# A change to a kernel

A Trainium2 kernel in raw Bass. Each change is traced through the code before it is run; then its result is given, and at the end why.

## The inputs

From the reference program:

~~~python
D_MODEL = 1024
BATCH = 1
SEQ = 128
DEPTH = 1
DEC_BATCH = 1
DEC_SEQ = 1024
PAST_LEN = 128
GRID_W = 64
D_MIX = D_MODEL
HEAD_DIM = 64
ATTN_WIDTH = D_MIX // 2
HYENA_WIDTH = D_MIX - ATTN_WIDTH
N_HEADS = ATTN_WIDTH // HEAD_DIM
N_KV_HEADS = 2
GQA_GROUP = N_HEADS // N_KV_HEADS
HY_GROUP_DIM = 64
HY_GROUPS = HYENA_WIDTH // HY_GROUP_DIM
ROPE_THETA = 10000.0
ROPE_FREQS = HEAD_DIM // 4
Q_BLOCK = 128
HY_ORDER = 2
HY_SHORT = 3
HY_DIRS = 2
HY_BANDS = 16
HY_POS_DIM = 1 + 2 * HY_BANDS
HY_FILTER_HIDDEN = 64
HY_DECAY_MIN = 3.0
HY_DECAY_MAX = 15.0
N_GROUPS = 4
EXPERTS_PER_GROUP = 8
N_EXPERTS = N_GROUPS * EXPERTS_PER_GROUP
TOP_K_INNER = 2
EXPERT_FF = D_MODEL // 4
Q_DIM = N_HEADS * HEAD_DIM
KV_DIM = N_KV_HEADS * HEAD_DIM
IN_WIDTH = Q_DIM + 2 * KV_DIM + (HY_ORDER + 1) * HYENA_WIDTH
DEEPNORM_ALPHA = (2.0 * DEPTH) ** 0.25
DEEPNORM_BETA = (8.0 * DEPTH) ** -0.25
EPS = 1e-6
kernel_name = 'hybrid_gqa_hyena_hmoe_diffusion_step'
~~~

The reference program's inputs, by name, type and shape:

~~~text
x_prompt: float32 [1, 128, 1024]
x_sample: float32 [1, 1024, 1024]
c: float32 [1, 1024]
cache_k: float32 [1, 1, 128, 2, 64]
cache_v: float32 [1, 1, 128, 2, 64]
c_ctx: float32 [1024]
w_mod: float32 [1, 1024, 6144]
b_mod: float32 [1, 6144]
w_in: float32 [1, 1024, 2304]
q_gain: float32 [1, 64]
k_gain: float32 [1, 64]
attn_out_gain: float32 [1, 512]
hy_short_w: float32 [1, 3, 1536]
hy_short_b: float32 [1, 1536]
hy_f_w1: float32 [1, 33, 64]
hy_f_b1: float32 [1, 64]
hy_f_w2: float32 [1, 64, 64]
hy_f_b2: float32 [1, 64]
hy_f_w3: float32 [1, 64, 2048]
hy_freq: float32 [1, 64]
hy_decay: float32 [1, 2048]
hy_skip: float32 [1, 2, 512]
hy_out_gain: float32 [1, 512]
w_out: float32 [1, 1024, 1024]
ln1_g: float32 [1, 1024]
ln1_b: float32 [1, 1024]
router_grp_w: float32 [1, 1024, 4]
router_grp_b: float32 [1, 4]
router_exp_w: float32 [1, 1024, 32]
router_exp_b: float32 [1, 32]
exp_w_gate: float32 [1, 32, 1024, 256]
exp_w_up: float32 [1, 32, 1024, 256]
exp_w_down: float32 [1, 32, 256, 1024]
ln2_g: float32 [1, 1024]
ln2_b: float32 [1, 1024]
~~~

## The kernel

This version passes the check below. Parts that the changes do not touch are left out, as marked.

~~~python
from contextlib import ExitStack
import concourse.bass as bass
import numpy as np
from concourse import mybir
ALU = mybir.AluOpType
ACT = mybir.ActivationFunctionType
AX = mybir.AxisListType
F32 = mybir.dt.float32
F32R = mybir.dt.float32r
I32 = mybir.dt.int32
P = 128
D = 1024
KT = D // P
LAT = 1024
CTX = 128
NLAT = LAT // P
NTILE = NLAT + 1
T = LAT + CTX
HEADS, KV, HD = 8, 2, 64
GQA = HEADS // KV
QKVW = (HEADS + 2 * KV) * HD
HW = 512
# ... lines 23 to 28 left out
HALF = HW // 2
# ... lines 30 to 34 left out
NEXP, EPG, NGRP = 32, 8, 4
FF = 256
ROUTE_W = NGRP + NEXP
MAX_BLOCKS = 50
MORE_BLOCKS = MAX_BLOCKS - NEXP
NO_ROW = 65536
ALPHA = 2.0 ** 0.25
EPS = 1e-6
# ... lines 43 to 49 left out
RSQRT_SEED = float(0x5F3759DF)
# ... lines 51 to 53 left out
def fourier_matrices():
# ... lines 55 to 57 left out
    for k1 in range(NCLS):
        ang = 2 * np.pi * ((p * (k1 + 16 * q)) % (2 * LAT)) / (2 * LAT)
        forward += [np.cos(ang), np.sin(ang), -np.sin(ang)]
        scale = (1.0 if k1 in (0, 8) else 2.0) / (2 * LAT)
# ... lines 62 to 86 left out
def small_tables():
    eye, one = np.eye(P), np.ones((P, P))
    upper = np.triu(np.ones((P, P)), 1)
# ... lines 90 to 92 left out
class Columns:
    count = 0
    def __init__(self, nc, start, end, dt=F32):
        self.nc, self.at, self.end, self.dt = nc, start, end, dt
    def take(self, width, pattern=None, rows=P, **sizes):
        assert self.at + width <= self.end, (self.at, width, self.end)
        Columns.count += 1
        with ExitStack() as place:
            if self.at:
                place.enter_context(self.nc.sbuf_tensor(f"before{Columns.count}", [P, self.at], F32))
            tensor = place.enter_context(self.nc.sbuf_tensor(f"buffer{Columns.count}", [P, width], self.dt))
        self.at += -(-width // 16) * 16
        ap = tensor[0:rows, :]
        return ap.rearrange(pattern, **sizes) if pattern else ap
def build(nc, I, O):
    ctx = ExitStack()
    with ctx:
        SB_COLS = 53200
        PS = ctx.enter_context(nc.psum_tensor("PS", [P, 8 * 512], F32))
        def bank(b, width=512, rows=P, at=0):
            return PS[0:rows, 512 * b + at:512 * b + at + width]
# ... lines 114 to 118 left out
        y_d = dram("expert_outputs", [2 * T + 4 * P, D])
        sems = {}
        def sem(name):
            if name not in sems:
                sems[name] = ctx.enter_context(nc.semaphore(name))
            return sems[name]
        keep = Columns(nc, 0, 4096)
        tables = keep.take(4 * P + 32)
        ident, ones, upper, row128 = (tables[:, P * i:P * (i + 1)] for i in range(4))
# ... lines 128 to 139 left out
        route_bias = keep.take(ROUTE_W)
# ... lines 141 to 153 left out
        stat = keep.take(3 * 144, "p (a n) -> p a n", a=3)
        logits = keep.take(NTILE * ROUTE_W, "p (t e) -> p t e", t=NTILE)
        slot_token = keep.take(MAX_BLOCKS).bitcast(I32)
        control = keep.take(64, rows=1).bitcast(I32)
# ... lines 158 to 165 stand in the diff
        no_token = decay[:, 66:67]
# ... lines 167 to 170 left out
        MATS0, WR0, TOP0 = 4096, 12032, 27392
# ... lines 172 to 219 left out
        mix_sq = low.take(2 * HW, "p (s c) -> p s c", s=2)
# ... lines 221 to 228 left out
        route_w = gates.take(KT * ROUTE_W, "p (k n) -> p k n", k=KT)
        x1 = Columns(nc, MATS0, TOP0).take(NTILE * D, "p (t n) -> p t n", t=NTILE)
        KT0, SPLIT0 = MATS0 + HEADS * T, MATS0 + HEADS * T + 4 * 10 * P
        low = Columns(nc, KT0, SPLIT0)
        sh2, sc2 = ([low.take(D) for _ in range(2)] for _ in range(2))
        ln1_b = low.take(D)
        low = Columns(nc, SPLIT0, TOP0)
        g1 = [low.take(D) for _ in range(2)]
        ln1_g = low.take(D)
        g2 = [low.take(D) for _ in range(2)]
        resid = low.take(D)
        xnorm = low.take(D)
        h2Tt = low.take(KT * P, "p (k n) -> p k n", k=KT)
        low = Columns(nc, TOP0, U0)
        mixT = low.take(2 * 4 * P, "p (r k n) -> p r k n", r=2, k=4)
        xres = low.take(2 * D, "p (r n) -> p r n", r=2)
        h2buf = low.take(2 * D, "p (r n) -> p r n", r=2)
# ... lines 246 to 277 left out
        row_gain = ex.take(D)
        ex = Columns(nc, TOP0, U0)
        ybuf = ex.take(2 * D, "p (r n) -> p r n", r=2)
        hT = ex.take(2 * 2 * P, "p (r s n) -> p r s n", r=2, s=2)
        gate_act = ex.take(2 * 2 * P, "p (r s n) -> p r s n", r=2, s=2)
        ln2_g, ln2_b = (ex.take(D) for _ in range(2))
# ... lines 284 to 296 stand in the diff
        FILTER_PART = {1: 1, 3: 1, 5: 1, 7: 1, 0: 2, 8: 2, 4: 2}
        SPEC_ITEMS = [(part, cls) for cls in (*range(NCLS, NCLS + CCLS), 1, 3, 5, 7, 0, 8, 4, 2, 6) for part in range(2)]
# ... lines 299 to 330 left out
        PAIRS = NTILE * HEADS // 2
# ... lines 332 to 338 stand in the diff
        SCALE_AT = {8 * t + 15: t for t in range(NLAT - 1)}
# ... lines 340 to 343 left out
        def _(sp):
            def load(dst, src, s, **kw):
                return sp.dma_start(dst, src, **kw).then_inc(sem(s), 16)
# ... lines 347 to 367 left out
            for c in range(4, COND_CHUNKS):
                sp.wait_ge(sem("parts_product"), c - 3)
# ... lines 370 to 373 left out
            for c in range(2):
                sp.wait_ge(sem("parts_product"), 5 + c)
# ... lines 376 to 379 left out
            sp.wait_ge(sem("window_ready"), NTILE)
            load_decay(1)
            sp.wait_ge(sem("window_ready"), 2 * NTILE)
            load_decay(2)
            sp.wait_ge(sem("qkv_product"), NTILE)
            load_w_in(2)
            sp.wait_ge(sem("window_ready"), 3 * NTILE)
            load_decay(3)
            sp.wait_ge(sem("qkv_product"), 2 * NTILE)
            load_w_in(QKV_CHUNKS)
            sp.wait_ge(sem("tiles_transformed"), 3 * PASSES)
            load(rot, I["rot"], "rot_loaded")
            for c in range(COND_CHUNKS, MOD_CHUNKS):
                f, i = divmod(2 * (c - COND_CHUNKS), 3)
                if i < 2 and f % 2 == 0 and f // 2 + 1 < HY_CHUNKS:
                    if f == 0:
                        sp.wait_ge(sem("qkv_product"), QKV_CHUNKS * NTILE)
                    else:
                        sp.wait_ge(sem("feature_product"), f)
                    load_w_in(QKV_CHUNKS + f // 2 + 1)
                if c == COND_CHUNKS:
                    sp.wait_ge(sem("taps_ready"), PASSES * NTILE)
                else:
                    sp.wait_ge(sem("parts_product"), c)
                load_w_mod(c)
            for r in range(3):
                sp.wait_ge(rs["spec"][r], SPEC_STORED[r])
            sp.wait_ge(sem("parts_product"), MOD_CHUNKS)
            load(mats[:, WAY_MATS:, :], I["mats"][:, WAY_MATS:, :], "mats_loaded")
            for r in range(2):
                sp.wait_ge(sem(f"mod_stored{r}"), 16 * ((MOD_CHUNKS - COND_CHUNKS) // 2))
            sp.wait_ge(sem("tokens_product"), 3 * FEATS)
            for q in range(2 * (NCLS + CCLS)):
                if q >= 2:
                    sp.wait_ge(sem("w_ready"), q - 1)
# ... lines 415 to 417 left out
            sp.wait_ge(sem("hyena_done"), 1)
# ... lines 419 to 426 left out
            sp.wait_ge(sem("out_stored"), 32)
            sp.wait_ge(sem("scores_ready"), len(ATT))
# ... lines 429 to 432 left out
            sp.wait_ge(sem("attn_product"), PAIRS)
# ... lines 434 to 436 left out
            x_tok = I["x_tok"].rearrange("(t p) n -> t p n", p=P)
# ... lines 438 to 441 left out
            def load_gate_up(s, e):
                for g, name in enumerate(("exp_w_gate", "exp_w_up")):
                    load(w_gu[:, s, g, :, :].rearrange("p k f -> p (k f)"),
                         I[name][e, :, :].rearrange("e (p k) f -> p (e k f)", k=KT), f"we_loaded{s}")
# ... lines 446 to 454 stand in the diff
                    load_down(1, slice(0, 1))
                sp.wait_ge(sem("h2_ready"), t + 1)
                load(h2_d[P * t:P * (t + 1), :], h2buf[:, t % 2, :], f"h2_stored{t % 2}")
            sp.wait_ge(sem("control_ready"), 1)
            pairs = sp.value_load(control[0:1, 60:61], min_val=1, max_val=(MAX_BLOCKS - 1) // 2)
            with sp.Fori(0, pairs) as i:
                for u in range(2):
                    e = sp.value_load(control[0:1, bass.ds(2 * i + u + 1, 1)], min_val=0, max_val=NEXP - 1)
                    sp.wait_ge(sem("up_product"), 2 * i + u + 1)
                    load_gate_up(u, bass.ds(e, 1))
                    e = sp.value_load(control[0:1, bass.ds(2 * i + u + 1, 1)], min_val=0, max_val=NEXP - 1)
                    sp.wait_ge(sem("block_done"), 2 * i + u + 1)
# ... lines 467 to 487 stand in the diff
            pool.memset(w3[HID:P, :], 0.0).then_inc(sem("cleared"), 1)
# ... lines 489 to 514 left out
            linked = [0]
            def link(ins):
                linked[0] += 1
                ins.then_inc(sem("pool_step"), 1)
# ... lines 519 to 526 stand in the diff
                pool.wait_ge(sem("sums_copied"), t + 1)
                link(pool.tensor_tensor(v[:, 0:8], tmp[:, 0:8], stat[:, 2, 16:24], ALU.add))
                if t:
                    pool.wait_ge(sem("scales_spread"), t)
                link(pool.tensor_scalar(r.bitcast(I32), v.bitcast(I32), -0.5, RSQRT_SEED, ALU.mult, ALU.add))
                for scale in (1.0, 2.0, 16.0):
                    link(pool.tensor_tensor(tmp, r, r, ALU.mult))
                    link(pool.tensor_tensor(tmp, tmp, v, ALU.mult))
                    link(pool.tensor_scalar(tmp, tmp, -3.0 * scale * scale, None, ALU.add))
                    link(pool.tensor_tensor(r, r, tmp, ALU.mult))
                link(pool.tensor_scalar(r, r, -1.0 / 8192, None, ALU.mult))
                pool.sem_inc(sem("scales_ready"), 1)
                x = U[0][:, t, :].rearrange("p (g d) -> p g d", g=8)
                pool.tensor_tensor(x, x, r[:, 8:16].unsqueeze(2).broadcast_to([P, 8, HD]), ALU.mult).then_inc(sem("mix_normed"), 1)
# ... lines 541 to 564 stand in the diff
            pool.memset(ybuf.rearrange("p r n -> p (r n)"), 0.0).then_inc(sem("cleared"), 1)
            pool.wait_ge(sem("cleared"), 4)
            pool.wait_ge(sem("h2_stored0"), 16 * 5)
            pool.wait_ge(sem("h2_stored1"), 16 * 4)
            last_token, last_row = pool.to_reg(T - 1), pool.to_reg(2 * T + 4 * P - 1)
            def gather_rows(s, b, count):
                pool.tensor_copy(token_col[:, s:s + 1], slot_token[:, b]).then_inc(sem("token_col_ready"), 1)
                pool.wait_ge(sem("token_col_ready"), count)
                pool.sem_inc(sem("rows_moving"), 1)
# ... lines 574 to 577 left out
            def send_rows(s, rows):
                pool.sem_inc(sem("rows_moving"), 1)
# ... lines 580 to 583 left out
            def scatter_rows(s, b, count):
                pool.wait_ge(sem("y_ready_to_send"), count)
# ... lines 586 to 596 left out
            pairs = pool.value_load(control[0:1, 60:61], min_val=1, max_val=(MAX_BLOCKS - 1) // 2)
# ... lines 598 to 604 left out
            for u in range(2):
                pool.tensor_copy(token_col[:, 4 + u:5 + u], slot_row[:, bass.ds(2 * pairs + u, 1)]).then_inc(sem("last_cols_ready"), 1)
            pool.wait_ge(sem("y_ready_to_send"), 2 * pairs + 2)
            pool.wait_ge(sem("last_cols_ready"), 2)
# ... lines 609 to 621 stand in the diff
            def own(ins):
                steps[0] += 1
                ins.then_inc(sem("act_step"), 1)
                act.wait_ge(sem("act_step"), steps[0])
# ... lines 626 to 645 left out
            def window(p, j):
# ... lines 647 to 649 left out
                act.activation(win[:, n % 2, :], decay, ACT.Exp, scale=ntime[:, j:j + 1]).then_inc(sem("window_ready"), 1)
            def square(p, j):
# ... lines 652 to 655 left out
                act.activation(sq[n % 2], hbuf[:, j, :, :].rearrange("p d c -> p (d c)"), ACT.Square).then_inc(sem("square_ready"), 1)
            def copy_spectrum(p, i):
# ... lines 658 to 664 left out
                act.dma_start(spec_d[o, cls, part, :, HALF * half:HALF * (half + 1)], spec_out[:, m % 3, :]).then_inc(
# ... lines 666 to 688 left out
            def modulate(k, t0, t1):
                c = int(t0 == LAT)
                act.activation(xT[:, k, t0:t1], xT[:, k, t0:t1], ACT.Identity, bias=mod_col[:, c, 0, k:k + 1],
                               scale=mod_col[:, c, 1, k:k + 1]).then_inc(sem("hT_ready"), 1)
# ... lines 693 to 761 left out
            for o in range(2):
                for idx, k in enumerate(CLS_ORDER):
                    act.wait_ge(sem("inverse_product"), 11 * o + idx + 1)
                    b = 4 + 2 * ((NCLS * o + idx) % 2)
                    if k in (0, 8):
                        ins = act.copy(AF_h[:, k, :], bank(b))
                    else:
                        ins = act.copy(AF_h[:, k:k + 9:8, :], PS[:, 512 * b:512 * (b + 2)].rearrange("p (i c) -> p i c", i=2))
                    ins.then_inc(sem("inverse_copied"), 1)
# ... lines 771 to 779 left out
            def exponent(i):
# ... lines 781 to 783 left out
                act.activation(probs[:, i % 2, 0:n], probs[:, i % 2, 0:n], ACT.Exp, bias=nmax[:, i:i + 1], scale=-1.0,
                               accum_out=psums[:, i:i + 1]).then_inc(sem("exp_ready"), 1)
            def square_hyena(t):
                if t:
                    act.wait_ge(sem("mix_meant"), t)
                act.activation(mix_sq[:, 1, :], U[0][:, t, :], ACT.Square).then_inc(sem("mix_squared"), 1)
            def square_attention(t):
# ... lines 791 to 793 left out
                act.activation(mix_sq[:, 0, :], out_bank(t), ACT.Square).then_inc(sem("attn_copied"), 1)
                act.copy(attnT[:, t, :, :].rearrange("p j n -> p (j n)"), out_bank(t)).then_inc(sem("attn_copied"), 1)
            def copy_sums(t):
                act.wait_ge(sem("squares_summed"), t + 1)
                if t:
                    act.wait_ge(sem("scales_ready"), t)
                act.copy(stat[:, 2, 16:24], bank(6 + t % 2, 8)).then_inc(sem("sums_copied"), 1)
            def gain_w_out(k):
                act.activation(w_out[:, k, :], w_out[:, k, :], ACT.Copy, scale=out_gain[:, k:k + 1]).then_inc(sem("w_out_gained"), 1)
# ... lines 803 to 829 left out
            for step in range(NTILE + 2):
# ... lines 831 to 835 left out
                act.wait_ge(sem("h2T_product"), t + 1)
                if t >= 1:
                    act.wait_ge(sem("logit_product"), t)
                act.copy(h2Tt[:, :, :], PS[:, 1024:2048].rearrange("p (k n) -> p k n", k=KT)).then_inc(sem("h2T_ready"), 1)
# ... lines 840 to 844 left out
            pairs = act.value_load(control[0:1, 60:61], min_val=1, max_val=(MAX_BLOCKS - 1) // 2)
            act.wait_ge(sem("h2_stored0"), 16 * 5)
            act.wait_ge(sem("h2_stored1"), 16 * 4)
            act.dma_start(ln2_g, I["ln2_g"].partition_broadcast(P)).then_inc(sem("ln2_loaded"), 16)
            act.dma_start(ln2_b, I["ln2_b"].partition_broadcast(P)).then_inc(sem("ln2_loaded"), 16)
# ... lines 850 to 853 left out
            gate(1, 1)
# ... lines 855 to 868 stand in the diff
                return nc.tensor.matmul(out, lhsT, rhs, start=start, stop=stop)
            def turn(out, in_):
                return nc.tensor.transpose(out, in_, ident)
# ... lines 872 to 901 left out
            def modulation_rows(c):
                pe.wait_ge(sem("parts_copied"), c + 1)
                mm(bank(7, CHUNK, rows=2, at=CHUNK), part_sum, parts(c)).then_inc(sem("mod_product"), 1)
# ... lines 905 to 911 left out
            def taps(p, j):
# ... lines 913 to 915 left out
                mm(taps_bank(n).rearrange("p (d c) -> p d c", d=2), h2T[:, P * j:P * (j + 1)], w3_taps(o, half)).then_inc(
# ... lines 917 to 951 left out
            def project_qkv(m):
                c, t = divmod(m, NTILE)
                pe.wait_ge(sem(f"w_loaded{c % 2}"), ring_count(c))
                if c == 0:
                    pe.wait_ge(sem("hT_ready"), KT * (1 + t // 4))
# ... lines 957 to 1123 left out
            def values(n, part):
# ... lines 1125 to 1132 left out
                tiles = [*range(NLAT), None] if t < NLAT else [NLAT]
# ... lines 1134 to 1149 left out
            def spread_scales(t):
                pe.wait_ge(sem("scales_ready"), t + 1)
# ... lines 1152 to 1182 left out
            def project_mix(t):
                pe.wait_ge(sem("mixT_ready"), t + 1)
                pe.wait_ge(sem("attn_scaled"), t + 1 if t == 0 else NTILE)
                if t >= 2:
                    pe.wait_ge(sem("resid_ready"), t - 1)
                for c in range(2):
                    for k in range(KT):
# ... lines 1190 to 1205 stand in the diff
            pe.wait_ge(sem("probsT_d"), len(ATT))
            turn_mix(0)
            pe.wait_ge(sem("w_out_gained"), KT)
            pe.wait_ge(sem("out_w_loaded"), 32)
# ... lines 1210 to 1215 stand in the diff
                    route(t - 2)
            pe.wait_ge(sem("routing_ready"), 1)
            flat = "p t n -> p (t n)"
            mm(bank(0, NTILE * NEXP), upper, r_all[:, :, :].rearrange(flat), True, False)
            mm(bank(0, NTILE * NEXP), ones, r_before[:, 0:NTILE, :].rearrange(flat), False, True)
            mm(bank(1, NEXP), ones, r_before[:, NTILE, :]).then_inc(sem("routing_product"), 1)
            pe.sem_inc(sem("x_transposed"), 1)
            pe.sem_inc(sem("block_done"), 1)
            pe.sem_inc(sem("up_product"), 1)
# ... lines 1225 to 1233 left out
            pairs = pe.value_load(control[0:1, 60:61], min_val=1, max_val=(MAX_BLOCKS - 1) // 2)
# ... lines 1235 to 1248 left out
            def down(s, loaded, count):
                pe.wait_ge(sem(f"wd_loaded{s}"), loaded)
                pe.wait_ge(sem("y_ready_to_send"), count)
# ... lines 1252 to 1258 left out
            with pe.Fori(0, pairs) as i:
                for u in range(2):
                    turn_rows(u, 16 * i + 16 * (u + 1))
# ... lines 1262 to 1275 stand in the diff
            steps = [0]
            def own(ins):
                steps[0] += 1
                ins.then_inc(sem("dve_step"), 1)
                dve.wait_ge(sem("dve_step"), steps[0])
            counts = {}
            def give(ins, name):
                counts[name] = counts.get(name, 0) + 1
                ins.then_inc(sem(name), 1)
                dve.wait_ge(sem(name), counts[name])
            def tt(out, a, b, op):
                return dve.tensor_tensor(out, a, b, op)
# ... lines 1288 to 1291 left out
            def scaled(out, a, s):
                own(dve.tensor_scalar(out, a, s, None, ALU.mult))
            def axpy(out, a, s, b, op=ALU.add):
                own(dve.scalar_tensor_tensor(out, a, s, b, ALU.mult, op))
            def rsqrt(out, v, tmp, name=None):
                own(dve.tensor_scalar(out.bitcast(I32), v.bitcast(I32), -0.5, RSQRT_SEED, ALU.mult, ALU.add))
                for scale in (1.0, 2.0, 16.0):
                    if out.shape[-1] == 1:
                        own(dve.scalar_tensor_tensor(tmp, out, out, v, ALU.mult, ALU.mult))
                    else:
                        own(tt(tmp, out, out, ALU.mult))
                        own(tt(tmp, tmp, v, ALU.mult))
                    own(dve.scalar_tensor_tensor(out, tmp, -3.0 * scale * scale, out, ALU.add, ALU.mult))
                last = dve.tensor_scalar(out, out, -1.0 / 8192, None, ALU.mult)
                own(last) if name is None else give(last, name)
# ... lines 1307 to 1451 left out
            def norm_scales(p):
                o, half = divmod(p, 2)
                v, r, tmp = col_v[:, 0:4], col_q[:, 0:4], col_t[:, 0:4]
# ... lines 1455 to 1464 left out
            def transform_taps(p):
# ... lines 1466 to 1477 left out
                for j, b in ((0, 4), (NLAT, 5)):
                    ins = tt(hbuf[0:1, j, :, :], hbuf[0:1, j, :, :], bank(b, HALF, rows=1, at=HALF).unsqueeze(1).broadcast_to(both), ALU.add)
# ... lines 1480 to 1496 left out
            def norm_and_rotate(t):
                x = qkv[:, t, 0:640]
                xh = x.rearrange(heads, h=10)
                v, r, tmp = (stat[:, i, 0:10] for i in range(3))
# ... lines 1501 to 1518 left out
            for f in range(FEATS):
# ... lines 1520 to 1524 left out
                for lc, (t0, t1) in enumerate(((0, LAT), (LAT, T))):
# ... lines 1526 to 1528 left out
                    ins = dve.scalar_tensor_tensor(out[:, t0:t1 - 1], PS[:, ps0 + t0 + 1:ps0 + t1], w[2], out[:, t0:t1 - 1],
# ... lines 1530 to 1552 left out
            dve.sem_inc(sem("hyena_done"), 1)
            dve.wait_ge(sem("cache_loaded"), 32)
            for s in range(10):
# ... lines 1556 to 1566 left out
                give(tt(k_split[:, r, 1, :, :, :], kk, k_split[:, r, 0, :, :, :].bitcast(F32), ALU.subtract), "split_ready")
            def maximum(i):
                n = NTILE * P if ATT[i][1] < NLAT else P
                dve.wait_ge(sem("scores_ready"), i + 1)
# ... lines 1571 to 1583 stand in the diff
                give(tt(x, x, out_bank(t), ALU.mult), "attn_scaled")
            maximum(0)
            for i in range(len(ATT)):
# ... lines 1587 to 1590 left out
                    dve.wait_ge(sem("attn_product"), i // 2 - 1)
                if ATT[i][1] < NLAT:
# ... lines 1593 to 1600 stand in the diff
            scale_attention(NLAT)
            def moments(x, at=0):
                for c in range(2):
                    own(dve.bn_stats(bn[:, at + 6 * c:at + 6 * c + 6], x[:, 512 * c:512 * (c + 1)]))
                own(dve.bn_aggr(bn[:, at + 12:at + 14], bn[:, at:at + 12]))
                own(dve.tensor_scalar(bn[:, at + 13:at + 14], bn[:, at + 13:at + 14], EPS, None, ALU.add))
                rsqrt(bn[:, at + 14:at + 15], bn[:, at + 13:at + 14], bn[:, at + 15:at + 16])
            def first_norm(t):
                dve.wait_ge(sem("mix_product"), t + 1)
                b = 4 + 2 * (t % 2)
                own(tt(resid, PS[:, 512 * b:512 * (b + 2)], g1[int(t == NLAT)], ALU.mult))
# ... lines 1612 to 1623 stand in the diff
                    first_norm(t - 1)
                if t >= 3:
                    take_logits(t - 3)
                if t == 2:
                    dve.wait_ge(sem("g2_loaded"), 32)
                    own(tt(g2[0], g2[0], g2[1], ALU.subtract))
            def first_largest(out, values, largest, eq, least, n):
                wide = [P, NTILE, n]
                own(tt(eq, values, largest.unsqueeze(2).broadcast_to(wide), ALU.is_equal))
# ... lines 1633 to 1638 stand in the diff
            give(tt(r_g, groups, r_max.unsqueeze(2).broadcast_to([P, NTILE, NGRP]), ALU.subtract), "exponents_shifted")
            dve.wait_ge(sem("exponents_taken"), 1)
            own(dve.tensor_reduce(r_pg, r_exp, AX.X, ALU.add))
# ... lines 1642 to 1662 left out
            for t in range(NTILE):
                ins = tt(r_before[:, t + 1, :], r_before[:, t, :], r_all[:, t, :], ALU.add)
# ... lines 1665 to 1678 left out
            for i in range(5):
                src, dst, step = r_scan[:, i % 2, :], r_scan[:, (i + 1) % 2, :], 1 << i
# ... lines 1681 to 1686 left out
            own(dve.tensor_reduce(r_eid[:, 0:MORE_BLOCKS], r_cmp, AX.X, ALU.add))
            own(dve.tensor_scalar(r_eid[:, 0:MORE_BLOCKS], r_eid[:, 0:MORE_BLOCKS], float(NEXP - 1), None, ALU.min))
            own(dve.tensor_copy(control[:, NEXP:MAX_BLOCKS], r_eid[0:1, 0:MORE_BLOCKS]))
# ... lines 1690 to 1695 stand in the diff
            rank = bank(0, NTILE * NEXP).rearrange("p (t n) -> p t n", t=NTILE)
# ... lines 1697 to 1726 left out
            pairs = dve.value_load(control[0:1, 60:61], min_val=1, max_val=(MAX_BLOCKS - 1) // 2)
            dve.sem_inc(sem("y_ready_to_send"), 1)
            def copy_turned(s, count):
                dve.wait_ge(sem("x_transposed"), count)
                dve.tensor_copy(xgT[:, s, :, :], PS[:, 0:1024].rearrange("p (k n) -> p k n", k=KT)).then_inc(sem("xT_ready"), 1)
# ... lines 1732 to 1736 left out
            def scale_outputs(s, b, scattered):
                dve.wait_ge(sem("row_scale_ready"), b + 1)
                dve.wait_ge(sem("y_ready_to_send"), b + 1)
# ... lines 1740 to 1743 left out
                dve.scalar_tensor_tensor(ybuf[:, s, :], PS[:, 2048:3072], row_scale[:, s, 0:1], row_gain, ALU.mult, ALU.mult).then_inc(
                    sem("y_ready_to_send"), 1)
            copy_turned(1, 2)
            hidden_rows(1, 1)
            with dve.Fori(0, pairs) as i:
                for u in range(2):
                    copy_turned(u, 2 * i + u + 3)
# ... lines 1751 to 1776 stand in the diff
    from concourse import mybir as _mybir
    from concourse.bass_utils import run_bass_kernel_spmd as _run
# ... lines 1779 to 1807 left out
    I = {k: nc.dram_tensor("in_" + k, list(v.shape), _mybir.dt.from_np(v.dtype), kind="ExternalInput").ap()
# ... lines 1809 to 1816 left out
~~~

## The check

Each version is built for the chip and then run in the instruction-level simulator with its race detector on. The run must end, and the outputs must be finite and agree with the reference within bounds. A version can fail by a data race, a semaphore race, a deadlock, NaN or inf, wrong values, a read of memory that it has not written, or a refusal by the build. The simulator fills memory that was never written with NaN and refuses most reads of bytes that still belong to an earlier tile.

## Change 1, to the kernel above

~~~diff
--- before.py
+++ after.py
@@ -158,8 +158,7 @@
         slot_of = keep.take(2 * NTILE).bitcast(I32)
         mix_w = keep.take(2 * NTILE, "p (c t) -> p c t", c=2)
         bn = keep.take(48)
-        row_moments = bn[:, 24:32].rearrange("p (t s) -> p t s", s=2)
-        row_stat = bn[:, 32:48].rearrange("p (i t) -> p i t", i=4)
+        row_mean, row_square, row_var, row_scaling, row_tmp = (bn[:, 9 * i:9 * i + 9] for i in range(5))
         token_col = keep.take(6).bitcast(I32)
         slot_row = decay[:, 0:MAX_BLOCKS + 2].bitcast(I32)
         clear_row = decay[:, 64:66].bitcast(I32)
@@ -284,13 +283,19 @@
         ex = Columns(nc, TAIL0, SB_COLS)
         xg = ex.take(2 * D, "p (r n) -> p r n", r=2)
         xgT = ex.take(2 * KT * P, "p (r k n) -> p r k n", r=2, k=KT)
-        YG, YN = 4, 3
+        YG_PARTS = ((0, 1), (1, 3), (3, 6), (6, 9))
         fin = Columns(nc, U0, TAIL0)
-        yg = fin.take(YG * 2 * D, "p (r c n) -> p r c n", r=YG, c=2)
+        yg_first = fin.take(6 * 2 * D, "p (r c n) -> p r c n", r=6, c=2)
+        yg_last = Columns(nc, KT0, KT0 + 3 * 2 * D).take(3 * 2 * D, "p (r c n) -> p r c n", r=3, c=2)
+        def yg(t0, t1):
+            return yg_first[:, t0:t1, :, :] if t0 < 6 else yg_last[:, t0 - 6:t1 - 6, :, :]
         AN = 4
         def mixed(t):
             return PS[:, 1024 * (t % AN):1024 * (t % AN + 1)]
-        ynorm = Columns(nc, TOP0, TOP0 + YN * D).take(YN * D, "p (r n) -> p r n", r=YN)
+        def y_of(t):
+            return yg(t, t + 1)[:, 0, 0, :]
+        unread = Columns(nc, KT0 + 3 * 2 * D, KT0 + 4 * 2 * D).take(2 * D, "p (r n) -> p r n", r=2)
+        GROUPS = ((0, 1), (1, 3), (3, 5), (5, 8))
         rs = {"spec": [sem(f"spectrum_stored{r}") for r in range(3)]}
         CLS_ORDER = (0, 8, 4, 2, 6, 1, 3, 5, 7)
         PART_OF = {0: 1, 8: 1, 4: 1, 2: 2, 6: 2}
@@ -332,7 +337,6 @@
         VALUES_A = {8 * t + 2 * j + 2: 4 * t + j for t in range(NTILE) for j in range(4)}
         VALUES_B = {8 * t + 2 * j + 3: 4 * t + j for t in range(NTILE) for j in range(4)}
         MIX_SQUARE_AT = {8 * t + 4: t for t in range(NTILE)}
-        MIX_SUM_AT = {8 * t + 7: t for t in range(NTILE)}
         SQUARE_AT = {8 * t + 9: t for t in range(NLAT)}
         SUM_AT = {8 * t + 10: t for t in range(NLAT)}
         SPREAD_AT = {8 * t + 14: t for t in range(NLAT)}
@@ -446,9 +450,9 @@
             def load_down(s, e):
                 load(w_dn[:, s, :, :], I["exp_w_down"][e, :, :].rearrange("e (s p) n -> p (e s) n", s=2), f"wd_loaded{s}")
             for t in range(NTILE):
-                if t >= 2:
-                    sp.wait_ge(sem("resid_ready"), t - 1)
-                    load(xres[:, t % 2, :], x_tok[t], f"xres_loaded{t % 2}")
+                if t + 2 < NTILE:
+                    sp.wait_ge(sem("resid_ready"), t + 1)
+                    load(xres[:, t % 2, :], x_tok[t + 2], f"xres_loaded{t % 2}")
                 if t == NLAT:
                     sp.wait_ge(sem("mix_product"), NTILE)
                     load_gate_up(1, slice(0, 1))
@@ -467,21 +471,15 @@
                     load_down(u, bass.ds(e, 1))
             for u in range(2):
                 sp.wait_ge(sem(f"y_scattered{u}"), 16 * pairs + 32)
-            y_rows = y_d[0:2 * T, :].rearrange("(c t p) n -> t p c n", c=2, p=P)
-            def load_outputs(t):
-                if t >= YG:
-                    sp.wait_ge(sem("outputs_mixed"), t - YG + 1)
-                load(yg[:, t % YG, :, :], y_rows[t], f"yg_loaded{t % YG}")
-            for t in range(YG):
-                load_outputs(t)
+            y_rows = y_d[0:2 * T, :].rearrange("(c t p) n -> c p t n", c=2, p=P)
+            for part, (t0, t1) in enumerate(YG_PARTS):
+                for c in range(2):
+                    load(yg(t0, t1)[:, :, c, :], y_rows[c, :, t0:t1, :], f"yg_loaded{part}")
             for t in range(NTILE):
-                if t + YG < NTILE:
-                    load_outputs(t + YG)
                 sp.wait_ge(sem("y_ready" if t < NLAT else "last_y_ready"), t + 1 if t < NLAT else 1)
                 out = O["lat"][P * t:P * (t + 1), :] if t < NLAT else O["ctx"]
-                load(out, ynorm[:, t % YN, :], f"y_stored{t % YN}")
-            for r in range(YN):
-                sp.wait_ge(sem(f"y_stored{r}"), 16 * len(range(r, NTILE, YN)))
+                load(out, y_of(t), "y_stored")
+            sp.wait_ge(sem("y_stored"), 16 * NTILE)
         @block.gpsimd
         def _(pool):
             pool.memset(h2T[HID:P, :], 0.0).then_inc(sem("cleared"), 1)
@@ -519,8 +517,16 @@
                 pool.wait_ge(sem("pool_step"), linked[0])
             for t in range(NTILE):
                 v, r, tmp = (stat[:, i, 0:16] for i in range(3))
+                pool.wait_ge(sem("mix_squared"), t + 1)
+                y = mix_sq[:, 1, :].rearrange("p (g d) -> p g d", g=8)
+                n = HD // 2
+                while n > 1:
+                    link(pool.tensor_tensor(y[:, :, 0:n], y[:, :, 0:n], y[:, :, n:2 * n], ALU.add))
+                    n //= 2
+                link(pool.tensor_tensor(v[:, 8:16], y[:, :, 0], y[:, :, 1], ALU.add))
+                pool.sem_inc(sem("mix_meant"), 1)
+                link(pool.tensor_scalar(v[:, 8:16], v[:, 8:16], 1.0 / HD, EPS, ALU.mult, ALU.add))
                 pool.wait_ge(sem("exp_ready"), 8 * t + 8)
-                pool.wait_ge(sem("mix_meant"), t + 1)
                 sums = psums[:, 8 * t:8 * t + 8]
                 link(pool.tensor_tensor(tmp[:, 0:8], sums, sums, ALU.mult))
                 link(pool.tensor_scalar(tmp[:, 0:8], tmp[:, 0:8], EPS, None, ALU.mult))
@@ -541,24 +547,34 @@
                 pool.wait_ge(sem("mix_normed"), t + 1)
             pool.wait_ge(sem("ln1_loaded"), 32)
             pool.wait_ge(sem("h2_rows_loaded"), 64)
+            n = linked[0]
+            def step(ins):
+                nonlocal n
+                n += 1
+                ins.then_inc(sem("pool_step"), 1)
+                pool.wait_ge(sem("pool_step"), n)
             for c in range(2):
-                pool.tensor_scalar(sc2[c], sc2[c], 1.0, None, ALU.add).then_inc(sem("scale_raised"), 1)
-            pool.wait_ge(sem("scale_raised"), 2)
-            n = linked[0]
+                spare = h2buf[:, c, :]
+                step(pool.tensor_scalar(sc2[c], sc2[c], 1.0, None, ALU.add))
+                step(pool.tensor_tensor(spare, sc2[c], ln1_b, ALU.mult))
+                step(pool.tensor_tensor(sh2[c], sh2[c], spare, ALU.add))
+                step(pool.tensor_tensor(sc2[c], sc2[c], ln1_g, ALU.mult))
+            pool.sem_inc(sem("h2_rows_ready"), 1)
             for t in range(NTILE):
-                c = int(t == NLAT)
-                pool.wait_ge(sem("xnorm_ready"), t + 1)
-                pool.tensor_tensor(x1[:, t, :], xnorm, ln1_g, ALU.mult).then_inc(sem("pool_step"), 1)
-                pool.wait_ge(sem("pool_step"), n + 1)
-                pool.tensor_tensor(x1[:, t, :], x1[:, t, :], ln1_b, ALU.add).then_inc(sem("pool_step"), 1)
-                pool.wait_ge(sem("pool_step"), n + 2)
-                if t >= 2:
-                    pool.wait_ge(sem(f"h2_stored{t % 2}"), 16 * (t // 2))
-                    pool.wait_ge(sem("h2T_product"), t - 1)
-                pool.tensor_tensor(h2buf[:, t % 2, :], x1[:, t, :], sc2[c], ALU.mult).then_inc(sem("pool_step"), 1)
-                pool.wait_ge(sem("pool_step"), n + 3)
-                pool.tensor_tensor(h2buf[:, t % 2, :], h2buf[:, t % 2, :], sh2[c], ALU.add).then_inc(sem("h2_ready"), 1)
-                n += 3
+                if t < NLAT:
+                    h2 = h2buf[:, t % 2, :]
+                    pool.wait_ge(sem("xnorm_ready"), t + 1)
+                    if t >= 2:
+                        pool.wait_ge(sem(f"h2_stored{t % 2}"), 16 * (t // 2))
+                        pool.wait_ge(sem("h2T_product"), t - 1)
+                    step(pool.tensor_tensor(h2, xnorm, sc2[0], ALU.mult))
+                    pool.tensor_tensor(h2, h2, sh2[0], ALU.add).then_inc(sem("h2_ready"), 1)
+                else:
+                    pool.wait_ge(sem("h2_ready"), NTILE)
+                step(pool.tensor_tensor(x1[:, t, :], xnorm, ln1_g, ALU.mult))
+                pool.sem_inc(sem("xnorm_free"), 1)
+                step(pool.tensor_tensor(x1[:, t, :], x1[:, t, :], ln1_b, ALU.add))
+            pool.sem_inc(sem("x1_ready"), 1)
             pool.wait_ge(sem("mix_product"), NTILE)
             pool.wait_ge(sem("resid_ready"), NTILE)
             pool.memset(xg.rearrange("p r n -> p (r n)"), 0.0).then_inc(sem("cleared"), 1)
@@ -609,13 +625,23 @@
             for u in range(2):
                 send_rows(u, token_col[:, 4 + u:5 + u])
             pool.wait_ge(sem("ln2_loaded"), 32)
-            for t in range(NLAT):
-                y = ynorm[:, t % YN, :]
-                pool.wait_ge(sem("ynorm_ready"), t + 1)
-                pool.tensor_tensor(y, y, ln2_g, ALU.mult).then_inc(sem("pool_step"), 1)
-                n += 1
-                pool.wait_ge(sem("pool_step"), n)
-                pool.tensor_tensor(y, y, ln2_b, ALU.add).then_inc(sem("y_ready"), 1)
+            for t0, t1 in GROUPS:
+                mean, square, v, r, tmp = (x[:, t0:t1] for x in (row_mean, row_square, row_var, row_scaling, row_tmp))
+                pool.wait_ge(sem("moments_taken"), 2 * t1)
+                step(pool.tensor_tensor(tmp, mean, mean, ALU.mult))
+                step(pool.tensor_tensor(v, square, tmp, ALU.subtract))
+                step(pool.tensor_scalar(v, v, EPS, None, ALU.add))
+                step(pool.tensor_scalar(r.bitcast(I32), v.bitcast(I32), -0.5, RSQRT_SEED, ALU.mult, ALU.add))
+                for scale in (1.0, 2.0, 16.0):
+                    step(pool.tensor_tensor(tmp, r, r, ALU.mult))
+                    step(pool.tensor_tensor(tmp, tmp, v, ALU.mult))
+                    step(pool.tensor_scalar(tmp, tmp, -3.0 * scale * scale, None, ALU.add))
+                    step(pool.tensor_tensor(r, r, tmp, ALU.mult))
+                step(pool.tensor_scalar(r, r, -1.0 / 8192, None, ALU.mult))
+                for t in range(t0, t1):
+                    pool.wait_ge(sem("y_gained"), t + 1)
+                    pool.scalar_tensor_tensor(y_of(t), y_of(t), row_scaling[:, t:t + 1], ln2_b, ALU.mult, ALU.add).then_inc(
+                        sem("y_ready"), 1)
         @block.scalar
         def _(act):
             steps = [0]
@@ -855,14 +881,19 @@
             with act.Fori(0, pairs) as i:
                 for u in range(2):
                     gate(u, 2 * i + u + 2)
-            def normalise(t):
-                act.wait_ge(sem("stats_ready"), t // 2 + 1)
-                if t >= YN:
-                    act.wait_ge(sem(f"y_stored{t % YN}"), 16 * (t // YN))
-                act.activation(ynorm[:, t % YN, :], mixed(t), ACT.Identity, bias=row_stat[:, 3, t % AN:t % AN + 1],
-                               scale=row_stat[:, 1, t % AN:t % AN + 1]).then_inc(sem("ynorm_ready"), 1)
+            def take_moments(t):
+                if t < AN:
+                    act.wait_ge(sem("outputs_mixed"), t + 1)
+                else:
+                    act.wait_ge(sem("residual_added"), t - AN + 1)
+                if t:
+                    act.wait_ge(sem("moments_taken"), 2 * t)
+                act.activation(unread[:, 0, :], mixed(t), ACT.Copy, scale=1.0 / D, accum_out=row_mean[:, t:t + 1]).then_inc(
+                    sem("moments_taken"), 1)
+                act.activation(unread[:, 1, :], mixed(t), ACT.Square, scale=D ** -0.5, accum_out=row_square[:, t:t + 1]).then_inc(
+                    sem("moments_taken"), 1)
             for t in range(NTILE):
-                normalise(t)
+                take_moments(t)
         @block.tensor
         def _(pe):
             def mm(out, lhsT, rhs, start=True, stop=True):
@@ -1190,16 +1221,19 @@
                         lhsT = attnT[:, t, k, :] if k < 4 else mixT[:, t % 2, k - 4, :]
                         last = mm(bank(4 + 2 * (t % 2) + c), lhsT, w_out[:, k, 512 * c:512 * (c + 1)], k == 0, k == KT - 1)
                 last.then_inc(sem("mix_product"), 1)
+            def turn_h2(t):
+                pe.wait_ge(sem("h2_ready"), t + 1)
+                if t:
+                    pe.wait_ge(sem("h2T_ready"), t)
+                for k in range(KT):
+                    last = turn(bank(2 + k // 4, P, at=P * (k % 4)), h2buf[:, t % 2, P * k:P * (k + 1)])
+                last.then_inc(sem("h2T_product"), 1)
             def route(t):
-                pe.wait_ge(sem("h2_ready"), t + 1)
+                pe.wait_ge(sem("h2T_ready"), t + 1)
                 if t:
                     pe.wait_ge(sem("logits_ready"), t)
                 for k in range(KT):
-                    last = turn(bank(2 + k // 4, P, at=P * (k % 4)), h2buf[:, t % 2, P * k:P * (k + 1)])
-                last.then_inc(sem("h2T_product"), 1)
-                pe.wait_ge(sem("h2T_ready"), t + 1)
-                for k in range(KT):
-                    last = mm(bank(2, ROUTE_W), h2Tt[:, k, :], route_w[:, k, :], k == 0, k == KT - 1)
+                    last = mm(bank(1, ROUTE_W), h2Tt[:, k, :], route_w[:, k, :], k == 0, k == KT - 1)
                 last.then_inc(sem("logit_product"), 1)
             pe.wait_ge(sem("max_ready"), len(ATT))
             pe.wait_ge(sem("probsT_a"), len(ATT))
@@ -1210,6 +1244,8 @@
             for t in range(NTILE + 2):
                 if t + 1 < NTILE:
                     turn_mix(t + 1)
+                if t >= 2:
+                    turn_h2(t - 2)
                 if t < NTILE:
                     project_mix(t)
                 if t >= 2:
@@ -1262,14 +1298,19 @@
                     down(1 - u, 16 * i + 16, 2 * i + u + 1)
                     gate_up(u, 32 * i + 32 * (u + 1), 2 * i + u + 2)
             down(1, 16 * pairs + 16, 2 * pairs + 1)
+            for t in range(AN):
+                for h in range(2):
+                    mm(mixed(t)[:, 512 * h:512 * (h + 1)], upper, x1[:, t, 512 * h:512 * (h + 1)], True, False)
             for t in range(NTILE):
-                pe.wait_ge(sem(f"yg_loaded{t % YG}"), 16 * (t // YG + 1))
+                for part, (t0, t1) in enumerate(YG_PARTS):
+                    if t == t0:
+                        pe.wait_ge(sem(f"yg_loaded{part}"), 32)
                 if t >= AN:
-                    pe.wait_ge(sem("ynorm_ready"), t - AN + 1)
+                    pe.wait_ge(sem("y_gained"), t - AN + 1)
                 for h in range(2):
                     for c in range(2):
-                        last = mm(mixed(t)[:, 512 * h:512 * (h + 1)], ident, yg[:, t % YG, c, 512 * h:512 * (h + 1)],
-                                  c == 0, c == 1)
+                        last = mm(mixed(t)[:, 512 * h:512 * (h + 1)], ident, yg(t, t + 1)[:, 0, c, 512 * h:512 * (h + 1)],
+                                  c == 0 and t >= AN, c == 1)
                 last.then_inc(sem("outputs_mixed"), 1)
         @block.vector
         def _(dve):
@@ -1571,13 +1612,6 @@
                 if i >= 2:
                     dve.wait_ge(sem("probs_transposed"), i - 1)
                 give(dve.tensor_scalar(probs[:, i % 2, 0:n], PS[:, 0:n], -1.0, None, ALU.mult, ALU.min, accum_out=nmax[:, i:i + 1]), "max_ready")
-            def mean_hyena(t):
-                v = stat[:, 0, 8:16]
-                dve.wait_ge(sem("mix_squared"), t + 1)
-                if t:
-                    dve.wait_ge(sem("scales_ready"), t)
-                own(dve.tensor_reduce(v, mix_sq[:, 1, :].rearrange("p (g d) -> p g d", g=8), AX.X, ALU.add))
-                give(dve.tensor_scalar(v, v, 1.0 / HD, EPS, ALU.mult, ALU.add), "mix_meant")
             def scale_attention(t):
                 x = attnT[:, t, :, :].rearrange("p j n -> p (j n)")
                 dve.wait_ge(sem("scales_spread"), t + 1)
@@ -1593,8 +1627,6 @@
                     give(dve.tensor_copy(probsT[:, i % 4, 4:9, :], PS[:, 2048:2688].rearrange("p (t n) -> p t n", t=5)), "probsT_d")
                 else:
                     give(dve.tensor_copy(bn[:, 0:1], ones[:, 0:1]), "probsT_d")
-                if i in MIX_SUM_AT:
-                    mean_hyena(MIX_SUM_AT[i])
                 if i in SCALE_AT:
                     scale_attention(SCALE_AT[i])
             scale_attention(NLAT - 1)
@@ -1612,12 +1644,20 @@
                 dve.wait_ge(sem(f"xres_loaded{t % 2}"), 16 * (t // 2 + 1))
                 give(dve.scalar_tensor_tensor(resid, xres[:, t % 2, :], ALPHA, resid, ALU.mult, ALU.add), "resid_ready")
                 if t:
-                    dve.wait_ge(sem("h2_ready"), t)
+                    dve.wait_ge(sem("xnorm_free"), t)
                 moments(resid)
                 give(dve.tensor_scalar(xnorm, resid, bn[:, 12:13], bn[:, 14:15], ALU.subtract, ALU.mult), "xnorm_ready")
+                if t == NLAT:
+                    h2 = h2buf[:, t % 2, :]
+                    dve.wait_ge(sem("h2_rows_ready"), 1)
+                    dve.wait_ge(sem(f"h2_stored{t % 2}"), 16 * (t // 2))
+                    dve.wait_ge(sem("h2T_product"), t - 1)
+                    own(tt(h2, xnorm, sc2[1], ALU.mult))
+                    tt(h2, h2, sh2[1], ALU.add).then_inc(sem("h2_ready"), 1)
+                    dve.wait_ge(sem("h2_ready"), NTILE)
             def take_logits(t):
                 dve.wait_ge(sem("logit_product"), t + 1)
-                give(tt(logits[:, t, :], bank(2, ROUTE_W), route_bias, ALU.add), "logits_ready")
+                give(tt(logits[:, t, :], bank(1, ROUTE_W), route_bias, ALU.add), "logits_ready")
             dve.wait_ge(sem("g1_loaded"), 32)
             for t in range(NTILE + 3):
                 if 1 <= t <= NTILE:
@@ -1633,6 +1673,7 @@
                 axpy(eq, eq, -64.0, row128[:, 0:n].unsqueeze(1).broadcast_to(wide))
                 own(dve.tensor_reduce(least, eq, AX.X, ALU.min))
                 own(tt(out, eq, least.unsqueeze(2).broadcast_to(wide), ALU.is_equal))
+            dve.wait_ge(sem("x1_ready"), 1)
             groups = logits[:, :, 0:NGRP]
             experts = logits[:, :, NGRP:].rearrange("p t (g e) -> p t g e", g=NGRP)
             own(dve.tensor_reduce(r_max, groups, AX.X, ALU.max))
@@ -1690,6 +1731,7 @@
             own(dve.tensor_scalar(r_eid[:, 60:61], ends[:, NEXP - 1:NEXP], float(NEXP), None, ALU.add))
             own(dve.tensor_copy(control[:, 61:62], r_eid[0:1, 60:61]))
             give(dve.tensor_scalar(control[:, 60:61], control[:, 61:62], 1, None, ALU.logical_shift_right), "control_ready")
+            scaled(upper, ident, ALPHA)
             sub(r_base, ends, r_blocks)
             own(dve.tensor_scalar(r_base, r_base, float(NEXP - 1), float(P), ALU.add, ALU.mult))
             sub(r_base, r_base, first_slot)
@@ -1751,26 +1793,26 @@
                     scale_outputs(1 - u, 2 * i + u, 16 * i + 16 * (u + 1))
                     hidden_rows(u, 2 * i + u + 2)
             scale_outputs(1, 2 * pairs, 16 * pairs + 16)
-            for t0 in range(0, NTILE, 2):
-                tiles = range(t0, min(t0 + 2, NTILE))
-                s0, s1 = t0 % AN, t0 % AN + len(tiles)
-                for t in tiles:
-                    a, stats = mixed(t), bn[:, 12 * (t % 2):12 * (t % 2) + 12]
-                    dve.wait_ge(sem("outputs_mixed"), t + 1)
-                    axpy(a, x1[:, t, :], ALPHA, a)
-                    for c in range(2):
-                        own(dve.bn_stats(stats[:, 6 * c:6 * c + 6], a[:, 512 * c:512 * (c + 1)]))
-                    own(dve.bn_aggr(row_moments[:, t % AN, :], stats))
-                v, r, tmp = (row_stat[:, i, s0:s1] for i in range(3))
-                own(dve.tensor_scalar(v, row_moments[:, s0:s1, 1], EPS, None, ALU.add))
-                rsqrt(r, v, tmp)
-                give(dve.scalar_tensor_tensor(row_stat[:, 3, s0:s1], row_moments[:, s0:s1, 0], -1.0, r, ALU.mult, ALU.mult),
-                     "stats_ready")
-            y = ynorm[:, NLAT % YN, :]
+            def add_residual(t):
+                dve.wait_ge(sem("outputs_mixed"), t + 1)
+                dve.scalar_tensor_tensor(mixed(t), x1[:, t, :], ALPHA, mixed(t), ALU.mult, ALU.add).then_inc(sem("residual_added"), 1)
+            def gain_rows(t):
+                dve.wait_ge(sem("moments_taken"), 2 * t + 2)
+                dve.scalar_tensor_tensor(y_of(t), mixed(t), row_mean[:, t:t + 1], ln2_g, ALU.subtract, ALU.mult).then_inc(
+                    sem("y_gained"), 1)
             dve.wait_ge(sem("ln2_loaded"), 32)
-            dve.wait_ge(sem("ynorm_ready"), NTILE)
-            own(tt(y, y, ln2_g, ALU.mult))
-            give(tt(y, y, ln2_b, ALU.add), "last_y_ready")
+            for t in range(NTILE):
+                if AN <= t:
+                    add_residual(t)
+                if t:
+                    gain_rows(t - 1)
+            gain_rows(NLAT)
+            mean, square, v, r, tmp = (x[:, NLAT:NTILE] for x in (row_mean, row_square, row_var, row_scaling, row_tmp))
+            own(dve.scalar_tensor_tensor(tmp, mean, mean, square, ALU.mult, ALU.subtract))
+            own(dve.tensor_scalar(v, tmp, -1.0, EPS, ALU.mult, ALU.add))
+            rsqrt(r, v, tmp)
+            dve.wait_ge(sem("y_gained"), NTILE)
+            give(dve.scalar_tensor_tensor(y_of(NLAT), y_of(NLAT), r, ln2_b, ALU.mult, ALU.add), "last_y_ready")
 def kernel(**inputs):
     import numpy as _np
     import concourse.bacc as _bacc
~~~

### Trace

1. Hunks in order.
 - `bn`: five 9-wide views replace `row_moments`/`row_stat` (45 of 48 columns).
 - Final buffers: `yg_first` (6 tiles at U0), `yg_last` (3 tiles at KT0), `y_of(t)`, `unread`, `GROUPS`; `ynorm` goes.
 - `MIX_SUM_AT` removed.
 - SP: `xres` loaded for t+2; output loads in four parts; a single `y_stored`.
 - Pool: hyena mean tree; folding of `sc2`/`sh2` through `h2buf`; h2 for t < 8; `xnorm_free`, `x1_ready`; final row scaling.
 - ACT: `take_moments` replaces `normalise`.
 - PE: `turn_h2` split from `route`, logits to bank 1; `upper` times `x1` into `mixed(0..3)`.
 - DVE: `mean_hyena` removed; tile 8's h2; `upper` becomes ALPHA·`ident`; `add_residual`, `gain_rows`.

2. Are the new SBUF places disjoint? KT0 = 4096 + 8·1152 = 13312; `x1` covers 4096 to 13312 and ends there. `yg_last` is 13312 to 19456, and `unread` 19456 to 21504, over `sh2`, `sc2`, `ln1_b`, `g1`, `ln1_g`, which are dead by the end. `yg_first` needs 12288 columns from U0; TAIL0 is left out and `take` asserts the bound, so no total can be formed. The bytes of `yg_last` are loaded only after both `y_scattered` waits.

3. Hyena mean on the pool. With n = 32, 16, 8, 4, 2 the tree folds 64 values to two, and `y[:, :, 0] + y[:, :, 1]` gives the sum. Every step goes through `link`, which waits on `pool_step`, so the Q7 cores are synchronised. Could `square_hyena(t)` deadlock on `mix_meant` ≥ t? It stands at i = 8t+4. The pool needs tile t-2 finished and `mix_squared` ≥ t, given at i = 8t-4. The last square is at i = 68 of 72. In this loop `v[:, 8:16]` is now written and read by the pool alone, so the removed `scales_ready` wait has nothing left to guard.

4. Folding. `sc2+1`, `spare = sc2*ln1_b`, `sh2 += spare`, `sc2 *= ln1_g` gives h2 = xnorm·g·(1+s) + b·(1+s) + sh, which is the old value. The earlier write of `h2buf` as `spare` comes after `ln1_loaded`, `h2_rows_loaded` and all of `mix_normed`. Whether attention data still lies in those columns is decided by left-out lines, so that stays open.

5. `h2_ready` with two incrementing engines. Pool gives 1 to 8. DVE gives one more after `xnorm_free` ≥ 8, which the pool raises after tile 7's `x1` multiply has completed, itself behind the h2 add on the same queue. A core finishes its share of the add before it starts its share of the multiply, so the eighth increment precedes DVE's. PE's wait for 8 cannot be met early. The reuse of `h2buf[0]` by tile 8 is guarded by `h2_stored0` ≥ 64 (tiles 0, 2, 4, 6) and `h2T_product` ≥ 7.

6. PE order in the routing loop. At t = 2 it is `turn_mix(3)`, `turn_h2(0)`, `project_mix(2)`, `route(0)`. At t = 8 `turn_h2(6)` needs `h2T_ready` ≥ 6, whose copy needs `logit_product` ≥ 5, from `route(4)` at t = 6. At t = 10 `turn_h2(8)` needs DVE's h2, which needs only `turn_h2(6)`. No cycle appears. Bank 1 is rewritten after `logits_ready`; which bank `turn_mix` uses is left out.

7. `xres`: SP loads tile t+2 after `resid_ready` ≥ t+1, so slot t%2 has been read. Tile 8's load at t = 6 is the last; the counts 16·(t//2+1) hold.

8. `scaled(upper, ident, ALPHA)`. Its earlier PE reader is the rank matmul, which precedes the `bank(1)` counts matmul carrying `routing_product`. `control` is derived from those counts, so that read is over. PE's later read comes after waits on DVE's `y_ready_to_send`. This place holds.

9. The new matmuls at the end of PE:
`down(1, 16 * pairs + 16, 2 * pairs + 1)`
`for t in range(AN):` ... `mm(mixed(t)[:, 512 * h:512 * (h + 1)], upper, x1[:, t, ...], True, False)`.
There is no wait between them. `mixed(t)` is `PS[:, 1024*t : 1024*(t+1)]`: t = 0 takes banks 0 and 1, t = 1 banks 2 and 3, t = 2 banks 4 and 5 (columns 2048 to 3072), t = 3 banks 6 and 7.
Question: is anything in those banks still wanted? DVE's `scale_outputs(1, 2 * pairs, 16 * pairs + 16)` evacuates the last block by reading `PS[:, 2048:3072]`, exactly `mixed(2)`.

10. Follow the counts. DVE starts `y_ready_to_send` at 1, and every `scale_outputs` adds one. The last `down` waits for 2·pairs+1, meaning that the block before it has left banks 4 and 5. The read of block 2·pairs raises the count to 2·pairs+2. No PE instruction after the last `down` waits for that value before `mixed(2)`.
With pairs = 20: PE passes at 41, computes block 40, and goes straight into the `x1` products, whose third tile starts a new group in bank 4. DVE's reader of block 40 runs after the block is done, and additionally waits for a scatter of `ybuf` slot 1 and for the row scale. Nothing orders the PE write after it.

11. Was there an ordering before? The old first matmul stood behind `yg_loaded`, which SP issues after `y_scattered`, hence after the last `scale_outputs`. In the new code `yg_loaded` stands after the `x1` matmuls, so it does not cover them. Queue order on PE orders `down` before the new matmuls, but says nothing about DVE. The Trainium skill's PSUM page says that a TensorE write and a VectorE read in one bank and quadrant at once raise a collision, and that hardware does not arbitrate.

12. The other three tiles. Banks 0 and 1 held turned rows that `copy_turned` took long before. The gate and up banks are left out, but the last `down` consumes hidden rows made from them.

13. The rest of the tail. `take_moments(t)` follows `outputs_mixed` or `residual_added`. `gain_rows(t)` waits 2t+2 moments and overwrites `y_of(t)` after PE has read it. PE reuses `mixed` for t ≥ 4 after `y_gained` ≥ t-3. Pool's groups wait 2·t1 moments and DVE handles tile 8. Square with scale D^-0.5 gives the mean square, and DVE's `-tmp + EPS` gives the variance.

14. Weighing. The open places (`turn_mix` bank, `spare`, TAIL0) rest on unseen lines. The missing order in banks 4 and 5 is in printed lines and holds on every schedule: PE starts overwriting the last expert block's outputs while DVE's read of them is unordered. If the overwrite won, the values would also be wrong, but the race detector should meet the conflict first. The forecast is a data race between PE's `mixed(2)` write and DVE's last `scale_outputs` read.

Verdict before the run: it fails with a data race (chance of passing: 7 in 100).

### Result

The version was refused by the build.

~~~text
ValueError: I-1411: Engine Pool is invalid for TensorScalarPtr instruction. Must be DVE. A scalar_tensor_tensor runs only on the Vector engine (DVE), and the compiler refuses the program. Use nc.vector.scalar_tensor_tensor
  line 1854, in kernel: build(nc, I, O)
  line 483, in build: @block.gpsimd
  line 643, in _: pool.scalar_tensor_tensor(y_of(t), y_of(t), row_scaling[:, t:t + 1], ln2_b, ALU.mult, ALU.add).then_inc(
~~~

## Trying a fix

The build refuses the row scaling added at line 643: it issues `pool.scalar_tensor_tensor`, whose TensorScalarPtr instruction is valid only on DVE. The changed lines put this fused multiply and add on the pool, where the old tail used two `pool.tensor_tensor` calls. No other printed pool line uses the call. The repair must keep y·scale + `ln2_b` on the pool: a `tensor_tensor` multiply by the column broadcast as in the `mix_normed` line, a completion wait through `step`, then the add carrying `y_ready`. Moving the work to DVE would undo the change's division. Steps 9 to 11 found a separate hazard that this refusal hides: `mixed(2)` is rewritten while `scale_outputs(1, 2 * pairs, 16 * pairs + 16)` may read it. PE must first wait for `y_ready_to_send` at 2·pairs+2.

~~~diff
--- before.py
+++ after.py
@@ -641,6 +641,7 @@
                 for t in range(t0, t1):
                     pool.wait_ge(sem("y_gained"), t + 1)
-                    pool.scalar_tensor_tensor(y_of(t), y_of(t), row_scaling[:, t:t + 1], ln2_b, ALU.mult, ALU.add).then_inc(
-                        sem("y_ready"), 1)
+                    y = yg(t, t + 1)[:, :, 0, :]
+                    step(pool.tensor_tensor(y, y, row_scaling[:, t:t + 1].unsqueeze(2).broadcast_to([P, 1, D]), ALU.mult))
+                    pool.tensor_tensor(y_of(t), y_of(t), ln2_b, ALU.add).then_inc(sem("y_ready"), 1)
         @block.scalar
         def _(act):
@@ -1299,4 +1300,5 @@
                     gate_up(u, 32 * i + 32 * (u + 1), 2 * i + u + 2)
             down(1, 16 * pairs + 16, 2 * pairs + 1)
+            pe.wait_ge(sem("y_ready_to_send"), 2 * pairs + 2)
             for t in range(AN):
                 for h in range(2):
~~~

Both replacement pool calls use the engine's plain tensor form, and `step` advances its own count, so the add reads a finished product. The PE wait is reachable: one initial increment plus 2·pairs+1 calls of `scale_outputs` give 2·pairs+2, and the last call needs only `down` and the pool's scatter. Remaining risks are the one-wide broadcast view, the two engines raising `h2_ready`, and buffer or bank overlaps resting on left-out lines. They weigh moderately against a pass. Chance of passing: 72 in 100.

The patched version passed the check.

The run confirms that the build takes the two `tensor_tensor` calls and the check passes; the patched version was not run on a chip. It cures the refusal and gives up the fused instruction. No run tested the PE wait alone; put before all four tiles, it also holds back `mixed(0)`, `mixed(1)` and `mixed(3)`, more order than the hazard of step 9 needs. The forecast's "needs only `down` and the pool's scatter" is false: `scale_outputs` also waits for `row_scale_ready`.

## Why change 1 failed

The rule that decides the case comes from the message: this instruction kind exists on the Vector engine alone. The build applies it to the engine and the kind of instruction, so shapes, waits and addresses play no part. Before the change the pool's last normalisation was a `tensor_tensor` multiply by `ln2_g` and a `tensor_tensor` add of `ln2_b`, while the row's scale was applied on ACT by `normalise`, so the pool never needed the fused form.

On a chip. The build refuses this version, so no program exists and nothing reaches a chip.

The trace in hindsight. Step 13 went wrong. It covered the tail with "Pool's groups wait 2·t1 moments and DVE handles tile 8", checking counts and arithmetic but never the added `pool.scalar_tensor_tensor(...)` as an instruction of its engine. That it was legal on the pool was assumed.

Step 6 says that DVE's h2 for tile 8 "needs only `turn_h2(6)`", which is false. `first_norm(8)` also waits for `mix_product` at 9, for `xnorm_free` at 8 and for the stores of `h2buf`. No cycle follows from the `mix_product` wait, because `project_mix(8)` stands at t = 8 on PE, ahead of `turn_h2(8)` at t = 10.

The printed code gave the hint. DVE's `rsqrt` uses `dve.scalar_tensor_tensor`, while the pool's versions of the same iteration spell it out with `tensor_tensor` and `tensor_scalar`. Every other printed `scalar_tensor_tensor` is on DVE.

Step 14 ranked the race first, but a refusal by the build precedes any race check. The race of steps 9 to 11 was never reached in the failing version. Its counts recheck: the last `scale_outputs` raises `y_ready_to_send` to `2 * pairs + 2`, and no printed wait there holds back PE's write to `mixed(2)`. The patched version adds that wait, so its pass does not show what the check would have said without it.

To carry over. When a change gives work to the pool, check each added instruction kind against its engine before checking waits; here a `scalar_tensor_tensor` on the pool is refused at build, ahead of any race.
